# Two hybrid transformer blocks with gating, convolution, attention, FFN and linear recurrence

A Trainium2 kernel in Tile, and a series of changes to it. Each change is traced through the code, then its result is given.

The kernel keeps most activations feature-major in groups of four [128, 512] tiles and streams the packed weights chunk by chunk through `w_load` and `w_split`. Each operand of a projection is split into a high and a low F32R part, and `mm3` sums three products of them in PSUM. PSUM holds two tags of four banks each: "mm" mainly for the `project` calls and "aux" mainly for norms, scores, transposes and attention outputs. Attention heads and most norms are Python generators that `tick` advances between matmuls by a credit budget, and that order fixes the order of first writes within each tag. Tile supplies the semaphores and gives each tile a slot at its first write.

## The inputs

The reference program's inputs, by name, type and shape:

~~~text
x: float32 [1, 512, 1024]
ln1_g: float32 [1, 1024]
w_in: float32 [1, 1024, 6656]
b_gate: float32 [1, 3, 1024]
sg_ln_g: float32 [1, 512]
sg_ln_b: float32 [1, 512]
sg_w: float32 [1, 8, 128, 128]
sg_b: float32 [1, 8, 128]
w_a_out: float32 [1, 512, 1024]
cv_w: float32 [1, 31, 512]
cv_b: float32 [1, 512]
cv_ln_g: float32 [1, 512]
cv_ln_b: float32 [1, 512]
w_b_out: float32 [1, 512, 1024]
q_norm_g: float32 [1, 64]
k_norm_g: float32 [1, 64]
w_c_out: float32 [1, 512, 1024]
w_out: float32 [1, 1024, 1024]
ln2_g: float32 [1, 1024]
w_up: float32 [1, 1024, 5632]
ffn_conv_w: float32 [1, 3, 5632]
ffn_conv_b: float32 [1, 5632]
w_down: float32 [1, 2816, 1024]
norm_g_2: float32 [1, 1024]
w_in_2: float32 [1, 1024, 6656]
conv_w_2: float32 [1, 4, 1024]
conv_b_2: float32 [1, 1024]
lru_w_a_2: float32 [1, 8, 128, 128]
lru_b_a_2: float32 [1, 1024]
lru_w_x_2: float32 [1, 8, 128, 128]
lru_b_x_2: float32 [1, 1024]
lru_lambda_2: float32 [1, 1024]
attn_sinks_2: float32 [1, 16]
w_rnn_out_2: float32 [1, 1024, 1024]
w_attn_out_2: float32 [1, 1024, 1024]
w_o_2: float32 [1, 1024, 1024]
final_norm_g_2: float32 [1024]
~~~

## The kernel

This version passes the check below.

~~~python
from contextlib import ExitStack
import concourse.bass as bass
import concourse.tile as tile
from concourse import mybir
from concourse._compat import with_exitstack
from concourse.masks import make_identity
F32 = mybir.dt.float32
F32R = mybir.dt.float32r
BF16 = mybir.dt.bfloat16
AF = mybir.ActivationFunctionType
ALU = mybir.AluOpType
P = 128
T = 512
D = 1024
KT = D // P
NT = T // P
NFF = 22
EPS = 1e-6
NEG = -1e30
CONV_LATE = 600
URGENT = 300
CH = 8
C_U, C_V, C_P, C_G = 0, 512, 1024, 1536
C_Q, C_K, C_VV, C_GATE = 2048, 2560, 3072, 3584
B_U, B_GR, B_Q, B_K, B_V, B_GA, B_MR, B_MA = 0, 1024, 2048, 3072, 3328, 3584, 4608, 5632
def _tile_cols(base, m):
    return list(range(base + m * P, base + (m + 1) * P))
def _head_perm(base, m):
    kvp, j = divmod(m, 4)
    h0, h1 = (2 * kvp) * 4 + j, (2 * kvp + 1) * 4 + j
    return [base + h0 * 64 + e for e in range(64)] + [base + h1 * 64 + e for e in range(64)]
def weight_plan():
    plan = []
    def rows(k):
        return list(range(k * P, (k + 1) * P))
    def add(name, ks, cols):
        for k in ks:
            plan.append((name, rows(k), cols))
    K8, K4 = range(8), range(4)
    for base in (C_V, C_VV):
        for k in K8:
            for m in range(4):
                add("w_in", [k], _tile_cols(base, m))
    for m in range(4):
        add("w_in", K8, _tile_cols(C_G, m))
        add("w_in", K8, _tile_cols(C_P, m))
    for base in (C_U, C_Q, C_K):
        for m in range(4):
            add("w_in", K8, _tile_cols(base, m))
    for br, nm in enumerate(("w_a_out", "w_b_out")):
        for m in range(8):
            add("w_in", K8, _tile_cols(C_GATE + br * D, m))
            add(nm, K4, _tile_cols(0, m))
        for m in range(8 if br == 0 else 0):
            add("w_in", K8, _tile_cols(C_GATE + 2 * D, m))
    for m in range(8):
        add("w_c_out", K4, _tile_cols(0, m))
    for m in range(8):
        add("w_out", K8, _tile_cols(0, m))
    for m in range(NFF):
        add("w_up", K8, _tile_cols(0, m))
        add("w_up", K8, _tile_cols(0, m + NFF))
    for m in range(8):
        add("w_down", range(NFF), _tile_cols(0, m))
    for k in K8:
        for m in range(2):
            add("w_in_2", [k], _tile_cols(B_V, m))
    for m in range(2):
        add("w_in_2", K8, _tile_cols(B_K, m))
    for base in (B_Q, B_GA):
        for m in range(8):
            add("w_in_2", K8, _head_perm(base, m))
    for m in range(9):
        if m < 8:
            add("w_in_2", K8, _tile_cols(B_U, m))
            add("w_in_2", K8, _tile_cols(B_GR, m))
        if m > 0:
            plan.append(("lru_w_a_2", m - 1, None))
            plan.append(("lru_w_x_2", m - 1, None))
    for m in range(8):
        add("w_in_2", K8, _tile_cols(B_MR, m))
        add("w_rnn_out_2", K8, _tile_cols(0, m))
    for m in range(8):
        add("w_in_2", K8, _tile_cols(B_MA, m))
        for k in K8:
            plan.append(("w_attn_out_2", _head_perm(0, k), _tile_cols(0, m)))
    for m in range(8):
        add("w_o_2", K8, _tile_cols(0, m))
    return plan
N_CHUNK = len(weight_plan()) // CH
_PRM = [
    ("ln1_g", 8), ("b_gate", 24), ("cv_w", 124), ("cv_b", 4), ("cv_ln_g", 4), ("cv_ln_b", 4),
    ("q_norm_g", 1), ("k_norm_g", 1), ("ln2_g", 8), ("ffn_conv_w", 132), ("ffn_conv_b", 44),
    ("norm_g_2", 8), ("conv_w_2", 32), ("conv_b_2", 8), ("lru_b_a_2", 8), ("lru_b_x_2", 8),
    ("lru_lambda_2", 8), ("final_norm_g_2", 8),
]
PO, _n = {}, 0
for _k, _c in _PRM:
    PO[_k] = _n
    _n += _c
N_PRM = _n
@with_exitstack
def tile_hybrid_two_block(ctx, tc, xT, wts, prm_d, row_d, sgw_d, rope_d, sink_d, out):
    nc = tc.nc
    V, A, G, PE = nc.vector, nc.scalar, nc.gpsimd, nc.tensor
    const = ctx.enter_context(tc.tile_pool(name="const", bufs=1))
    wp = ctx.enter_context(tc.tile_pool(name="wp", bufs=3))
    pm = ctx.enter_context(tc.tile_pool(name="pm", bufs=4, space=bass.MemoryType.PSUM))
    cnt = [0]
    def nm(s):
        cnt[0] += 1
        return f"{s}{cnt[0]}"
    def bank(tag="mm"):
        return pm.tile([P, 512], F32, tag=tag, name=nm(tag))
    raw, conv = {}, {}
    def w_load(c):
        if c < N_CHUNK and c not in raw:
            raw[c] = wp.tile([P, CH * P], F32, tag="raw", bufs=2, name=f"raw{c}")
            if c == 0:
                for q in (slice(0, 512), slice(512, 1024)):
                    nc.sync.dma_start(out=raw[c][:, q], in_=wts[c][:, q])
            else:
                nc.sync.dma_start(out=raw[c], in_=wts[c])
    def w_split(c):
        if c < N_CHUNK and c not in conv:
            w_load(c)
            if c < N_CHUNK - 5:
                h = wp.tile([P, CH * P], F32R, tag="wh", name=f"wh{c}")
                l = wp.tile([P, CH * P], F32R, tag="wl", name=f"wl{c}")
            else:
                g = grp()
                h, l = (g[:, q : q + 2].rearrange("p a b -> p (a b)") for q in (0, 2))
            step = 512 if c == 0 else CH * P
            for o in range(0, CH * P, step):
                if c == 0 and o == 0:
                    V.tensor_copy(out=h[:, o : o + step], in_=raw[c][:, o : o + step])
                else:
                    A.copy(out=h[:, o : o + step], in_=raw[c][:, o : o + step])
                V.tensor_tensor(
                    out=l[:, o : o + step], in0=raw[c][:, o : o + step],
                    in1=h[:, o : o + step].bitcast(F32), op=ALU.subtract,
                )
            conv[c] = (h, l)
    wpos = [0]
    def take(n, width=P):
        res = []
        for _ in range(n * P // width):
            c, o = divmod(wpos[0], CH)
            if o == 0 or not res:
                for cc in range(c, c + 3):
                    w_split(cc)
                for cc in range(c, c + 5):
                    w_load(cc)
            h, l = conv[c]
            res.append((h[:, o * P : o * P + width], l[:, o * P : o * P + width]))
            wpos[0] += width // P
        return res
    lanes, clk = {"a": [], "b": []}, {"t": 0, "credit": 0.0, "rate": 1.0, "a": 2, "b": 1}
    def add_bg(gen, lane="a"):
        task = [gen, 0, lane]
        lanes[lane].append(task)
        return task
    def step(task):
        cost, delay = next(task[0], (0, None))
        if delay is None:
            lanes[task[2]].remove(task)
        else:
            task[1] = clk["t"] + delay
        clk["credit"] -= cost
    def tick():
        clk["t"] += 1
        clk["credit"] = min(clk["credit"] + clk["rate"], 2 * clk["rate"] + 1)
        while clk["credit"] > 0:
            todo = [x for k in lanes for x in lanes[k][: clk[k]] if x[1] <= clk["t"]]
            if not todo:
                break
            step(todo[0])
    def finish(*tasks):
        for task in tasks:
            while task in lanes[task[2]]:
                step(task)
    spool = ctx.enter_context(tc.tile_pool(name="sums", bufs=1))
    dp = ctx.enter_context(tc.tile_pool(name="dram", bufs=1, space=bass.MemoryType.DRAM))
    spill = [dp.tile([P, T], F32, name=f"spill{m}") for m in range(KT)]
    prm = const.tile([P, N_PRM], F32, name="prm")
    n0 = PO["b_gate"]
    prm0 = const.tile([P, n0], F32, name="prm0")
    A.dma_start(out=prm0, in_=prm_d[:, 0:n0])
    S2 = spool.tile([P, T], F32, name="S2")
    warm = S2[:, 0 : T // 2].bitcast(BF16)
    V.memset(warm, 0.0)
    zero = const.tile([P, 1], F32, name="zero")
    V.memset(zero, 0.0)
    A.activation(S2[:, T - 1 : T], zero, AF.Identity)
    onesD = const.tile([P, P], F32, name="onesD")
    V.memset(onesD, 1.0 / D)
    onesDr = const.tile([P, P], F32R, name="onesDr")
    V.tensor_copy(out=onesDr, in_=onesD)
    ident = const.tile([P, P], F32, name="ident")
    make_identity(nc, ident)
    eps = const.tile([P, 8], F32, name="eps")
    for i in range(8):
        V.memset(eps[:, i : i + 1], (i + 1) * EPS)
    gp = ctx.enter_context(tc.tile_pool(name="gp", bufs=14))
    def grp(dt=F32R):
        return gp.tile([P, 4, T], dt, tag="g", name=nm("g"))
    class Area:
        def __init__(self, name, **bufs):
            self.es = ExitStack()
            self.pool = self.es.enter_context(tc.tile_pool(name=name, bufs=1, reuse_waits="tile"))
            self.bufs = bufs
        def tile(self, shape, dt=F32, tag="t"):
            return self.pool.tile(shape, dt, tag=tag, bufs=self.bufs[tag], name=nm(tag))
        def tmp(self, dt=F32):
            return self.tile([P, T], dt)
        def close(self):
            self.es.close()
    area = [None]
    def tmp(dt=F32):
        return area[0].tmp(dt)
    def urgent():
        return tc.high_priority(offset=URGENT)
    def pr(name, i=0):
        c = PO[name] + i
        return prm0[:, c : c + 1] if c < n0 else prm[:, c : c + 1]
    def split(src, h, l, eng="a"):
        if eng == "a":
            A.copy(out=h, in_=src)
        else:
            V.tensor_copy(out=h, in_=src)
        V.tensor_tensor(out=l, in0=src, in1=h.bitcast(F32), op=ALU.subtract)
    def mm3(ps, l, r, start, stop):
        (lh, ll), (rh, rl) = l, r
        PE.matmul(ps, lhsT=lh, rhs=rh, start=start, stop=False)
        PE.matmul(ps, lhsT=lh, rhs=rl, start=False, stop=False)
        PE.matmul(ps, lhsT=ll, rhs=rh, start=False, stop=stop)
    def project(acts, n=None, tag="mm"):
        n = n or len(acts)
        ps = bank(tag)
        w = take(n)
        for k in range(n):
            mm3(ps, w[k], acts[k], k == 0, k == n - 1)
            if k % 4 == 3:
                tick()
        return ps
    def split_eps(src, h, l, times=1):
        A.activation(h, src, AF.Identity, bias=eps[:, times - 1 : times])
        V.scalar_tensor_tensor(
            out=l, in0=src, scalar=times * EPS, in1=h.bitcast(F32), op0=ALU.add, op1=ALU.subtract
        )
    def rsqrt(y, v, scale=1.0, tag="t"):
        A.activation(y, v, AF.Abs_reciprocal_sqrt, scale=scale)
        t = area[0].tile([P, v.shape[-1]], F32, tag)[0 : v.shape[0]]
        V.scalar_tensor_tensor(out=t, in0=y, scalar=-0.5 * scale, in1=y, op0=ALU.mult, op1=ALU.mult)
        V.tensor_tensor(out=t, in0=t, in1=v, op=ALU.mult)
        V.scalar_tensor_tensor(out=y, in0=t, scalar=1.5, in1=y, op0=ALU.add, op1=ALU.mult)
    def mean_sq(S, tok=False, tag="aux", times=8):
        n = S.shape[-1]
        sh, sl = tmp(F32R)[:, 0:n], tmp(F32R)[:, 0:n]
        if times:
            split_eps(S, sh, sl, times)
        else:
            split(S, sh, sl)
        ps = bank(tag)[:, 0:n]
        PE.matmul(ps, lhsT=onesDr, rhs=sh, start=True, stop=False)
        PE.matmul(ps, lhsT=onesDr, rhs=sl, start=False, stop=True)
        if not tok:
            return ps, None
        pt = bank(tag)
        for i in range(NT):
            c = slice(i * P, (i + 1) * P)
            PE.matmul(pt[:, 2 * i : 2 * i + 2], lhsT=sh[:, c], rhs=onesDr[:, 0:2], start=True, stop=False)
            PE.matmul(pt[:, 2 * i : 2 * i + 2], lhsT=sl[:, c], rhs=onesDr[:, 0:2], start=False, stop=True)
        return ps, pt
    def rms_r(ps):
        y = tmp()[:, 0 : ps.shape[-1]]
        rsqrt(y, ps)
        return y
    def rms_tok(pt):
        y = area[0].tile([P, 2 * NT], F32, "s")
        rsqrt(y, pt[:, 0 : 2 * NT], tag="s")
        return y
    def columns(R, tag="aux"):
        ps = bank(tag)
        for i in range(NT):
            PE.transpose(ps[:, i * P : (i + 1) * P], R[:, i * P : (i + 1) * P], ident)
        y = area[0].tile([P, NT], F32, "s")
        V.tensor_copy(out=y, in_=ps[:, 0:T:P])
        return y
    def scaled_parts(x, g, h, l):
        first = A.activation(h, x, AF.Identity, scale=g)
        V.scalar_tensor_tensor(
            out=l, in0=x, scalar=g, in1=h.bitcast(F32), op0=ALU.mult, op1=ALU.subtract
        )
        return first
    def pieces(hs, ls):
        return [(hs[k // 4][:, k % 4], ls[k // 4][:, k % 4]) for k in range(4 * len(hs))]
    def split_all(srcs):
        res = pieces([grp() for _ in srcs], [grp() for _ in srcs])
        for k, (h, l) in enumerate(res):
            split(srcs[k // 4][:, k % 4], h, l)
        return res
    def accumulate_sq(S, x, first):
        if first:
            A.activation(S, x, AF.Square)
        else:
            sq = tmp()[:, 0 : x.shape[-1]]
            A.activation(sq, x, AF.Square)
            V.tensor_tensor(out=S, in0=S, in1=sq, op=ALU.add)
    area[0] = Area("b1", t=15, s=6, B=4, stat=1, sel=1, selb=1, zeros=1)
    ps = bank("aux")
    for _ in range(8):
        PE.matmul(ps, lhsT=warm[:, 0:P], rhs=warm, start=True, stop=True)
    xs = [grp(F32), grp(F32)]
    for k in range(KT):
        nc.sync.dma_start(out=xs[k // 4][:, k % 4], in_=xT[k])
        if k < 2:
            w_load(k)
    nc.sync.dma_start(out=prm[:, n0:], in_=prm_d[:, n0:])
    xs = [xs[k // 4][:, k % 4] for k in range(KT)]
    xgH, xgL = [grp(), grp()], [grp(), grp()]
    xg = pieces(xgH, xgL)
    S = tmp()
    hH, hL = [grp(), grp()], [grp(), grp()]
    hh = pieces(hH, hL)
    vv = grp(F32)
    rt = {}
    def normed():
        ps, pt = mean_sq(S, tok=True)
        rt["tok"] = rms_tok(pt)
        R0 = rms_r(ps)
        for j in range(KT):
            hf = tmp()
            V.scalar_tensor_tensor(
                out=hf, in0=xs[j], scalar=pr("ln1_g", j), in1=R0, op0=ALU.mult, op1=ALU.mult
            )
            split(hf, *hh[j])
    for k in range(2):
        first = scaled_parts(xs[k], pr("ln1_g", k), *xg[k])
        with tc.issue_after(first.ins):
            if k == 0:
                w_split(0)
            accumulate_sq(S, xs[k], k == 0)
    pvs = []
    for which in range(2):
        pv = [bank(("mm", "aux")[which]) for _ in range(NT)]
        pvs.append(pv)
        for k in range(KT):
            (w,) = take(4, 512)
            cols = [slice(t * P, (t + 1) * P) for t in range(NT)]
            if which == 0 and k == 0:
                for i, (a, b) in enumerate(((0, 0), (0, 1), (1, 0))):
                    for t in range(NT):
                        PE.matmul(pv[t], lhsT=xg[k][a][:, cols[t]], rhs=w[b], start=i == 0, stop=False)
            else:
                for t in range(NT):
                    mm3(pv[t], (xg[k][0][:, cols[t]], xg[k][1][:, cols[t]]), w, k == 0, k == KT - 1)
            if which == 0 and k + 2 < KT:
                scaled_parts(xs[k + 2], pr("ln1_g", k + 2), *xg[k + 2])
                accumulate_sq(S, xs[k + 2], False)
            if which == 0 and k == KT - 1:
                normed()
    sgw = grp(F32)[:, 0:2].rearrange("p a b -> p (a b)")
    nc.sync.dma_start(out=sgw, in_=sgw_d)
    row = grp(F32)[:, 0:3].rearrange("p a b -> p (a b)")
    nc.sync.dma_start(out=row, in_=row_d)
    st = area[0].tile([P, 4 * NT], F32, "stat")
    vs = grp(F32)
    for t in range(NT):
        A.activation(
            vs[:, t], pvs[0][t], AF.Gelu_apprx_tanh, scale=rt["tok"][:, 2 * t : 2 * t + 1],
            accum_out=st[:, t : t + 1],
        )
    for t in range(NT):
        r = rt["tok"][:, 2 * t : 2 * t + 1]
        A.activation(vv[:, t], pvs[1][t], AF.Identity, scale=r)
    def sg_norm():
        for g in range(8):
            c = slice(g * P, (g + 1) * P)
            G.affine_select(
                out=sgw[:, c], in_=sgw[:, c], compare_op=ALU.is_ge, fill=0.0, base=0,
                pattern=[[1, P]], channel_multiplier=-1,
            )
        V.tensor_scalar(out=st[:, 0:NT], in0=st[:, 0:NT], scalar1=1.0 / 512, scalar2=None, op0=ALU.mult)
        for t in range(NT):
            v = vs[:, t]
            V.tensor_scalar(out=v, in0=v, scalar1=st[:, t : t + 1], scalar2=None, op0=ALU.subtract)
            sq = tmp()
            A.activation(sq, v, AF.Square, accum_out=st[:, NT + t : NT + t + 1])
            yield 0.4, 0
        rs = st[:, 2 * NT : 3 * NT]
        V.tensor_scalar(
            out=st[:, NT : 2 * NT], in0=st[:, NT : 2 * NT], scalar1=1.0 / 512, scalar2=EPS, op0=ALU.mult, op1=ALU.add
        )
        rsqrt(rs, st[:, NT : 2 * NT], tag="s")
        yield 0.5, 0
        for t in range(NT):
            v = vs[:, t]
            V.scalar_tensor_tensor(
                out=v, in0=v, scalar=rs[:, t : t + 1], in1=row[:, 0:T], op0=ALU.mult, op1=ALU.mult
            )
            V.tensor_tensor(out=v, in0=v, in1=row[:, T : 2 * T], op=ALU.add)
            yield 1.3, 0
    norm_task = add_bg(sg_norm())
    cin, acc = grp(F32), grp(F32)
    def conv31(i):
        c, a = cin[:, i], acc[:, i]
        A.activation(a, c, AF.Identity, scale=pr("cv_w", 30 * 4 + i), bias=pr("cv_b", i))
        with tc.high_priority(offset=-CONV_LATE):
            for d in range(1, 31):
                V.scalar_tensor_tensor(
                    out=a[:, d:T], in0=c[:, 0 : T - d], scalar=pr("cv_w", (30 - d) * 4 + i), in1=a[:, d:T],
                    op0=ALU.mult, op1=ALU.add,
                )
    clk.update(rate=1.6)
    for i in range(4):
        ps = project(hh)
        sg = tmp()
        A.activation(sg, ps, AF.Sigmoid)
        ps = project(hh)
        V.tensor_tensor(out=cin[:, i], in0=sg, in1=ps, op=ALU.mult)
        conv31(i)
    us = grp(F32)
    for m in range(4):
        ps = project(hh)
        A.activation(us[:, m], ps, AF.Gelu_apprx_tanh)
    finish(norm_task)
    ya4 = grp(F32)
    def sg_mix():
        pss = [bank("aux") for _ in range(4)]
        for m in range(4):
            for c in range(NT):
                for e in range(2):
                    g = 2 * m + e
                    PE.matmul(
                        pss[m][e * 64 : e * 64 + 64, c * P : (c + 1) * P], lhsT=vs[:, c, g * 64 : g * 64 + 64],
                        rhs=sgw[:, g * P : (g + 1) * P], start=True, stop=True,
                    )
        for m in range(4):
            ya = ya4[:, m].rearrange("p (c t) -> p c t", c=NT)
            bs = row[:, 2 * T + m * P : 2 * T + (m + 1) * P].unsqueeze(1).to_broadcast([P, NT, P])
            V.tensor_tensor(out=ya, in0=pss[m].rearrange("p (c t) -> p c t", c=NT), in1=bs, op=ALU.add)
            V.tensor_tensor(out=ya4[:, m], in0=ya4[:, m], in1=us[:, m], op=ALU.mult)
            yield 1.3, 0
    mix_task = add_bg(sg_mix())
    selD = tmp()
    V.memset(selD, 0.0)
    for j in range(4):
        V.memset(selD[0:64, 10 * j : 10 * j + 1], 1.0 / 64)
        V.memset(selD[64:128, 10 * j + 1 : 10 * j + 2], 1.0 / 64)
    sel = area[0].tile([P, 32], F32R, "sel")
    V.tensor_copy(out=sel, in_=selD[:, 0:32])
    selB = area[0].tile([P, 4, P], F32R, "selb")
    zeros = area[0].tile([P, T], F32, "zeros")
    V.memset(zeros, 0.0)
    selBf = tmp()
    V.memset(selBf, 0.0)
    for base in (0, 32):
        blk = selBf[base : base + 8]
        V.memset(blk, 1.0)
        blk = blk.rearrange("p (a b) -> p a b", a=4)
        G.affine_select(
            out=blk, in_=blk, compare_op=ALU.is_ge, fill=0.0, base=0, pattern=[[P, 4], [1, P]],
            channel_multiplier=-64,
        )
        G.affine_select(
            out=blk, in_=blk, compare_op=ALU.is_ge, fill=0.0, base=63, pattern=[[-P, 4], [-1, P]],
            channel_multiplier=64,
        )
    V.tensor_copy(out=selB, in_=selBf.rearrange("p (a b) -> p a b", a=4))
    def qk_norm(f, gname, scale):
        parts = []
        for j in range(4):
            sq = tmp()
            A.activation(sq, f[:, j], AF.Square)
            sh, sl = tmp(F32R), tmp(F32R)
            split_eps(sq, sh, sl)
            parts.append((sh, sl))
            yield 1.02, 0
            if j % 2 == 1:
                yield 0, 2
                if j == 1:
                    pss = bank("aux")
                for i in (j - 1, j):
                    s8 = sel[:, 8 * i : 8 * i + 8]
                    PE.matmul(pss[0:8], lhsT=s8, rhs=parts[i][0], start=i == 0, stop=False)
                    PE.matmul(pss[0:8], lhsT=s8, rhs=parts[i][1], start=False, stop=i == 3)
        r2 = tmp(F32R)
        A.copy(out=r2, in_=zeros)
        with urgent():
            y = tmp()
            rsqrt(y[0:8], pss[0:8])
            if scale != 1.0:
                V.tensor_scalar(out=y[0:8], in0=y[0:8], scalar1=scale, scalar2=None, op0=ALU.mult)
            A.copy(out=r2[0:8], in_=y[0:8])
            V.tensor_tensor(out=r2[32:40], in0=y[0:8], in1=r2[0:8].bitcast(F32), op=ALU.subtract)
        yield 3.5, 5
        for j in range(4):
            ps = bank("aux")
            PE.matmul(ps, lhsT=selB[:, j], rhs=r2, start=True, stop=True)
            V.scalar_tensor_tensor(
                out=f[:, j], in0=f[:, j], scalar=pr(gname), in1=ps, op0=ALU.mult, op1=ALU.mult
            )
            yield 0.66, 0
    fq, fk = grp(F32), grp(F32)
    heads, ready = [], []
    def queue_heads():
        yield from qk_norm(fq, "q_norm_g", 0.125)
        while len(ready) < 2:
            yield 0, 1
        yield from qk_norm(fk, "k_norm_g", 1.0)
        heads.extend(add_bg(attention(m)) for m in range(4))
    for f in (fq, fk):
        for m in range(4):
            A.copy(out=f[:, m], in_=project(hh))
        ready.append(f)
        if f is fq:
            qk_task = add_bg(queue_heads())
    def high_low(f, r, o, g):
        A.copy(out=g[r], in_=f[r])
        V.tensor_tensor(out=g[o], in0=f[r], in1=g[r].bitcast(F32), op=ALU.subtract)
    def low_high(g, r, o, g2):
        A.copy(out=g2[o], in_=g[r].bitcast(F32))
        A.copy(out=g2[r], in_=g[o].bitcast(F32))
    yc = []
    offs = [0, 128, 384, 768]
    betas, done = {}, set()
    def attention(m):
        def beta(m):
            if m not in betas:
                betas[m] = [area[0].tile([P, 1280], F32, "B") for _ in range(2)]
            return betas[m]
        goes = [[[(m, 3)], [(m, 2), (m, 0)]]]
        if m % 2 == 0:
            goes.append([[(m, 1), (m + 1, 1)]])
        beta(m)
        for tiles in goes:
            z = []
            for blocks in tiles:
                pss, c0 = [bank("aux") for _ in range(2)], 0
                for mm, i in blocks:
                    cx = (i + 1) * P
                    for e in range(2):
                        r = slice(e * 64, e * 64 + 64)
                        z.append((mm, i, e, pss[e][:, c0 : c0 + cx]))
                        PE.matmul(
                            z[-1][-1], lhsT=fq[r, mm, i * P : cx], rhs=fk[r, mm, 0:cx], start=True, stop=True
                        )
                    c0 += cx
            for mm, i, e, ps in z:
                cx = (i + 1) * P
                qs = slice(i * P, cx)
                F, R = tmp(), tmp()
                Bi = beta(mm)[e][:, offs[i] : offs[i] + cx]
                A.activation(F[:, 0:cx], ps, AF.Sigmoid, scale=-1.0)
                A.activation(Bi, ps, AF.Sigmoid)
                for x, fill in ((F[:, qs], 1.0), (Bi[:, qs], 0.0)):
                    G.affine_select(
                        out=x, in_=x, compare_op=ALU.is_gt, fill=fill, base=0, pattern=[[-1, P]],
                        channel_multiplier=1,
                    )
                V.tensor_tensor_scan(
                    out=R[:, 0:cx][:, ::-1], data0=F[:, 0:cx][:, ::-1], data1=zero.to_broadcast([P, cx]),
                    initial=1.0, op0=ALU.mult, op1=ALU.add,
                )
                V.tensor_tensor(out=Bi[:, 0 : cx - 1], in0=Bi[:, 0 : cx - 1], in1=R[:, 1:cx], op=ALU.mult)
                yield 0.2 + 0.27 * (i + 1), 0
        if m % 2 == 0:
            done.add(m + 1)
        while m % 2 and m not in done:
            yield 0, 1
        Bs = betas[m]
        yield 0, 1
        parts = {}
        for j in range(NT):
            n = (NT - j) * P
            for e in range(2):
                ps = bank("aux")
                for i in range(j, NT):
                    PE.transpose(
                        ps[:, (i - j) * P : (i - j + 1) * P],
                        Bs[e][:, offs[i] + j * P : offs[i] + (j + 1) * P], ident,
                    )
                parts[j, e] = tmp()[:, 0:n]
                if e == 0:
                    A.copy(out=parts[j, e], in_=ps[:, 0:n])
                else:
                    V.tensor_copy(out=parts[j, e], in_=ps[:, 0:n])
            yield 0.1 + 0.13 * (NT - j), 1
        po = bank("aux")
        for j in range(NT):
            for e in range(2):
                PE.matmul(
                    po[e * 64 : e * 64 + 64, j * P : T], lhsT=vv[:, j, m * P + e * 64 : m * P + e * 64 + 64],
                    rhs=parts[j, e], start=j == 0, stop=j == NT - 1,
                )
        if not yc:
            yc.append(grp(F32))
        A.copy(out=yc[0][:, m], in_=po)
        yield 0, 0
    def cv_norm():
        def mean2(tiles, times):
            s = tmp()
            V.tensor_tensor(out=s, in0=tiles[0], in1=tiles[1], op=ALU.add)
            V.tensor_tensor(out=s, in0=s, in1=tiles[2], op=ALU.add)
            V.tensor_tensor(out=s, in0=s, in1=tiles[3], op=ALU.add)
            return mean_sq(s, times=times)[0]
        ts = [acc[:, i] for i in range(4)]
        ps = mean2(ts, 0)
        yield 4.08, 0
        for i in range(4):
            V.scalar_tensor_tensor(out=ts[i], in0=ps, scalar=-2.0, in1=ts[i], op0=ALU.mult, op1=ALU.add)
        sqs = []
        for i in range(4):
            sqs.append(tmp())
            A.activation(sqs[i], ts[i], AF.Square)
        yield 2.4, 0
        ps = mean2(sqs, 4)
        r = tmp()
        rsqrt(r, ps, 2.0)
        yield 8.16, 0
        for i in range(4):
            V.tensor_tensor(out=ts[i], in0=ts[i], in1=r, op=ALU.mult)
            sg = tmp()
            A.activation(sg, ts[i], AF.Sigmoid, scale=pr("cv_ln_g", i), bias=pr("cv_ln_b", i))
            V.tensor_scalar(
                out=ts[i], in0=ts[i], scalar1=pr("cv_ln_g", i), scalar2=pr("cv_ln_b", i),
                op0=ALU.mult, op1=ALU.add,
            )
            V.tensor_tensor(out=ts[i], in0=ts[i], in1=sg, op=ALU.mult)
            yield 1.6, 0
    finish(mix_task)
    mg = [grp(F32), grp(F32)]
    mg = [mg[m // 4][:, m % 4] for m in range(KT)]
    clk.update(rate=1.7)
    def gate(m, br, sg):
        A.activation(sg, project(hh), AF.Sigmoid, bias=pr("b_gate", br * 8 + m))
        return sg
    for br, y in enumerate((ya4, acc)):
        if br == 1:
            finish(cv_task)
        ys = split_all([y])
        for m in range(KT):
            sg = gate(m, br, tmp())
            ps = project(ys)
            if br == 0:
                V.tensor_tensor(out=mg[m], in0=sg, in1=ps, op=ALU.mult)
            else:
                V.tensor_tensor(out=sg, in0=sg, in1=ps, op=ALU.mult)
                V.tensor_tensor(out=mg[m], in0=mg[m], in1=sg, op=ALU.add)
        if br == 0:
            cv_task = add_bg(cv_norm(), "b")
            sgs = [grp(F32), grp(F32)]
            sgs = [gate(m, 2, sgs[m // 4][:, m % 4]) for m in range(KT)]
    finish(qk_task)
    finish(*heads)
    ys = split_all(yc)
    mgs = pieces([grp(), grp()], [grp(), grp()])
    for m in range(KT):
        ps = project(ys)
        V.tensor_tensor(out=sgs[m], in0=sgs[m], in1=ps, op=ALU.mult)
        V.tensor_tensor(out=mg[m], in0=mg[m], in1=sgs[m], op=ALU.add)
        split(mg[m], *mgs[m])
    area[0].close()
    area[0] = Area("ffn", t=12, s=6, g=3)
    def residual(ps, res, x, g, parts, S, m, scale=None):
        V.tensor_tensor(out=x, in0=ps, in1=res, op=ALU.add)
        scaled_parts(x, g, *parts)
        accumulate_sq(S, x, m == 0)
    X = [grp(F32), grp(F32)]
    X = [X[m // 4][:, m % 4] for m in range(KT)]
    xg = pieces([grp(), grp()], [grp(), grp()])
    S = tmp()
    xres = []
    for m in range(KT):
        x = tmp()
        nc.sync.dma_start(out=x, in_=xT[m])
        ps = project(mgs)
        residual(ps, x, X[m], pr("ln2_g", m), xg[m], S, m)
    with urgent():
        R1 = rms_r(mean_sq(S)[0])
    h2 = pieces([grp(), grp()], [grp(), grp()])
    def norm2():
        for k in range(KT):
            hf = tmp()
            V.scalar_tensor_tensor(
                out=hf, in0=X[k], scalar=pr("ln2_g", k), in1=R1, op0=ALU.mult, op1=ALU.mult
            )
            split(hf, *h2[k])
            yield 1.3, 0
    norm_task = add_bg(norm2())
    clk.update(rate=0.7)
    EARLY = 4
    ffs = []
    def up_conv(m, early):
        y, a = project(xg if early else h2), tmp()
        if early:
            ps, y = y, tmp()
            V.tensor_tensor(out=y, in0=ps, in1=R1, op=ALU.mult)
        A.activation(a, y, AF.Identity, scale=pr("ffn_conv_w", 88 + m), bias=pr("ffn_conv_b", m))
        for d in (1, 2):
            V.scalar_tensor_tensor(
                out=a[:, d:T], in0=y[:, 0 : T - d], scalar=pr("ffn_conv_w", (2 - d) * 44 + m), in1=a[:, d:T],
                op0=ALU.mult, op1=ALU.add,
            )
        return a
    cur = []
    for m in range(NFF):
        if m == EARLY:
            finish(norm_task)
        a = up_conv(m, m < EARLY)
        A.activation(a, a, AF.Silu)
        b = up_conv(m + NFF, m < EARLY)
        V.tensor_tensor(out=a, in0=a, in1=b, op=ALU.mult)
        if not cur:
            ng = len(ffs) // 2
            cur = [area[0].tile([P, 4, T], F32R, "g") if ng < 3 else grp()]
            cur = [cur[0][:, q] for q in range(4)]
        h, l = cur.pop(0), cur.pop(0)
        split(a, h, l)
        ffs.append((h, l))
    xg3 = pieces([grp(), grp()], [grp(), grp()])
    S = S2
    for m in range(KT):
        ps = project(ffs)
        residual(ps, X[m], X[m], pr("norm_g_2", m), xg3[m], S, m)
        nc.sync.dma_start(out=spill[m], in_=X[m])
    area[0].close()
    area[0] = Area("b2", t=12, s=24, v=1, vd=1, p=4, u=6, rope=2, mask=1, sink=1, s8=3)
    VV = area[0].tile([P, NT, 256], F32, "v")
    pv = [bank("aux") for _ in range(NT)]
    for k in range(KT):
        (w,) = take(2, 256)
        for t in range(NT):
            c = slice(t * P, (t + 1) * P)
            mm3(pv[t][:, 0:256], (xg3[k][0][:, c], xg3[k][1][:, c]), w, k == 0, k == KT - 1)
    cos, sin = area[0].tile([P, T], F32, "rope"), area[0].tile([P, T], F32, "rope")
    nc.sync.dma_start(out=cos, in_=rope_d[0])
    nc.sync.dma_start(out=sin, in_=rope_d[1])
    sink = area[0].tile([P, 16], F32, "sink")
    nc.sync.dma_start(out=sink, in_=sink_d)
    mask = area[0].tile([P, 3, P], F32, "mask")
    V.memset(mask, 0.0)
    for i, (w, fill) in enumerate(((-1, 8 * NEG), (-1, 1.0), (1, 1.0))):
        G.affine_select(
            out=mask[:, i], in_=mask[:, i], compare_op=ALU.is_ge, fill=fill, base=0, pattern=[[w, P]],
            channel_multiplier=-w,
        )
    with urgent():
        R2 = rms_r(mean_sq(S, tag="mm")[0])
        V.tensor_tensor(out=cos, in0=cos, in1=R2, op=ALU.mult)
        V.tensor_tensor(out=sin, in0=sin, in1=R2, op=ALU.mult)
    lam = prm[:, PO["lru_lambda_2"] : PO["lru_lambda_2"] + 8]
    sp4, hb = area[0].tile([P, 8], F32, "s8"), area[0].tile([P, 16], F32, "s8")
    def softplus():
        def s8():
            return area[0].tile([P, 8], F32, "s")
        ab, e, z, w, q = s8(), s8(), s8(), s8(), s8()
        V.tensor_scalar(out=ab, in0=lam, scalar1=-1.0, scalar2=None, op0=ALU.mult)
        V.tensor_tensor(out=ab, in0=ab, in1=lam, op=ALU.min)
        A.activation(e, ab, AF.Exp)
        V.tensor_scalar(out=z, in0=e, scalar1=2.0, scalar2=None, op0=ALU.add)
        V.reciprocal(out=z, in_=z)
        V.tensor_tensor(out=z, in0=z, in1=e, op=ALU.mult)
        V.tensor_tensor(out=w, in0=z, in1=z, op=ALU.mult)
        V.tensor_scalar(out=q, in0=w, scalar1=1.0 / 19, scalar2=1.0 / 17, op0=ALU.mult, op1=ALU.add)
        for d in (15, 13, 11, 9, 7, 5, 3, 1):
            V.tensor_tensor(out=q, in0=q, in1=w, op=ALU.mult)
            V.tensor_scalar(out=q, in0=q, scalar1=1.0 / d, scalar2=None, op0=ALU.add)
        V.tensor_tensor(out=q, in0=q, in1=z, op=ALU.mult)
        V.tensor_scalar(out=q, in0=q, scalar1=8.0, scalar2=None, op0=ALU.mult)
        V.tensor_scalar(out=sp4, in0=lam, scalar1=-4.0, scalar2=0.0, op0=ALU.mult, op1=ALU.max)
        V.tensor_tensor(out=sp4, in0=sp4, in1=q, op=ALU.add)
        V.tensor_scalar(
            out=hb, in0=prm[:, PO["lru_b_a_2"] : PO["lru_b_a_2"] + 16], scalar1=0.5, scalar2=None, op0=ALU.mult
        )
    softplus()
    h3 = pieces([grp(), grp()], [grp(), grp()])
    def norm3():
        for k in range(KT):
            hf = tmp()
            V.scalar_tensor_tensor(
                out=hf, in0=X[k], scalar=pr("norm_g_2", k), in1=R2, op0=ALU.mult, op1=ALU.mult
            )
            split(hf, *h3[k])
            yield 1.3, 0
    norm_task = add_bg(norm3())
    clk.update(rate=0.70)
    def rope(ps):
        f, sh = tmp(), tmp()
        V.stream_shuffle(sh, ps, [i + 8 if i < 8 else i - 8 if i < 16 else i for i in range(32)])
        V.tensor_tensor(out=f, in0=ps, in1=cos, op=ALU.mult)
        V.tensor_tensor(out=sh, in0=sh, in1=sin, op=ALU.mult)
        V.tensor_tensor(out=f, in0=f, in1=sh, op=ALU.add)
        return f
    lo, hi = slice(0, 64), slice(64, 128)
    KS = [grp(), grp()]
    for kvp in range(2):
        f = rope(project(xg3))
        if kvp == 0:
            rtok = columns(R2, "mm")
        for e, (r, o) in enumerate(((lo, hi), (hi, lo))):
            high_low(f, r, o, KS[kvp][:, 2 * e])
            low_high(KS[kvp][:, 2 * e], r, o, KS[kvp][:, 2 * e + 1])
    for t in range(NT):
        A.activation(VV[:, t], pv[t][:, 0:256], AF.Identity, scale=rtok[:, t : t + 1])
    VD = area[0].tile([P, NT - 1, 256], F32, "vd")
    V.tensor_tensor(out=VD, in0=VV[:, 0 : NT - 1], in1=VV[:, 1:NT], op=ALU.subtract)
    ya = []
    def window_attention(kvp, n):
        nk = P if n == 0 else 2 * P
        qs = slice(n * P, (n + 1) * P)
        ks = slice((n + 1) * P - nk, (n + 1) * P)
        prs = []
        for e in range(2):
            kv = 2 * kvp + e
            S4 = area[0].tile([P, 4, P], F32, "p")
            prs.append(S4)
            m4, nm4, es, sm = (area[0].tile([P, 4], F32, "s") for _ in range(4))
            per = T // nk
            for j0 in range(0, 4, per):
                ps = bank("aux")
                for d in range(per):
                    z, q = ps[:, d * nk : (d + 1) * nk], QS[kv][:, j0 + d, qs]
                    PE.matmul(z, lhsT=q, rhs=KS[kvp][:, 2 * e, ks], start=True, stop=False)
                    PE.matmul(z, lhsT=q, rhs=KS[kvp][:, 2 * e + 1, ks], start=False, stop=True)
                z = ps.rearrange("p (d k) -> p d k", d=per)
                x = S4[:, j0 : j0 + per]
                if n == 0:
                    V.tensor_tensor(out=x, in0=z, in1=mask[:, 0:1].to_broadcast([P, 4, P]), op=ALU.add)
                else:
                    A.copy(out=x, in_=z[:, :, P:nk])
                    V.copy_predicated(x, mask[:, 1:2].bitcast(mybir.dt.int32).to_broadcast([P, 2, P]), z[:, :, 0:P])
                yield 0.5, 0
            V.tensor_reduce(out=m4, in_=S4, axis=mybir.AxisListType.X, op=ALU.max)
            sk = sink[:, kv * 4 : kv * 4 + 4]
            V.scalar_tensor_tensor(out=m4, in0=m4, scalar=0.125, in1=sk, op0=ALU.mult, op1=ALU.max)
            V.tensor_scalar(out=nm4, in0=m4, scalar1=-1.0, scalar2=None, op0=ALU.mult)
            V.tensor_tensor(out=es, in0=sk, in1=m4, op=ALU.subtract)
            A.activation(es, es, AF.Exp)
            for j in range(4):
                A.activation(
                    S4[:, j], S4[:, j], AF.Exp, scale=0.125, bias=nm4[:, j : j + 1], accum_out=sm[:, j : j + 1]
                )
            yield 0.95, 1
            V.tensor_tensor(out=sm, in0=sm, in1=es, op=ALU.add)
            V.reciprocal(out=sm, in_=sm)
            V.tensor_tensor(out=S4, in0=S4, in1=sm.unsqueeze(2).to_broadcast([P, 4, P]), op=ALU.mult)
            yield 0.9, e
        own, prev = [tmp(), tmp()], []
        for e in range(2):
            ps = bank("aux")
            for j in range(4):
                PE.transpose(ps[:, j * P : (j + 1) * P], prs[e][:, j], ident)
            A.copy(out=own[e], in_=ps)
            if n > 0:
                prev.append(tmp())
                V.tensor_tensor(
                    out=prev[e].rearrange("p (a b) -> p a b", a=4), in0=ps.rearrange("p (a b) -> p a b", a=4),
                    in1=mask[:, 2:3].to_broadcast([P, 4, P]), op=ALU.mult,
                )
        yield 1.4 if n else 0.1, 2
        po = bank("aux")
        sums = [(VV[:, n], own)] + ([(VD[:, n - 1], prev)] if n else [])
        for i, (v, w) in enumerate(sums):
            for e in range(2):
                f = kvp * P + e * 64
                PE.matmul(
                    po[e * 64 : e * 64 + 64], lhsT=v[:, f : f + 64], rhs=w[e], start=i == 0, stop=i == len(sums) - 1
                )
        y = ya[kvp][:, :, qs]
        V.scalar_tensor_tensor(
            out=y, in0=po.rearrange("p (a b) -> p a b", a=4), scalar=0.5, in1=y, op0=ALU.mult, op1=ALU.mult
        )
        yield 0.66, 5
    def silu2(ps, out):
        t = tmp()
        A.activation(t, ps, AF.Tanh, scale=0.5)
        V.scalar_tensor_tensor(out=out, in0=t, scalar=1.0, in1=ps, op0=ALU.add, op1=ALU.mult)
    QS = [grp() for _ in range(4)]
    for kvp in range(2):
        for j in range(4):
            f = rope(project(xg3))
            high_low(f, lo, hi, QS[2 * kvp][:, j])
            high_low(f, hi, lo, QS[2 * kvp + 1][:, j])
    finish(norm_task)
    clk.update(rate=1.05)
    units = []
    for kvp in range(2):
        ya.append(grp(F32))
        for j in range(4):
            silu2(project(h3), ya[kvp][:, j])
        units += [add_bg(window_attention(kvp, n)) for n in range(NT)]
    yr = [grp(F32), grp(F32)]
    def lru(m, u, uh, ul):
        ps, pi = project([(uh, ul)]), project([(uh, ul)])
        t, i, v = tmp(), tmp(), tmp()
        A.activation(t, ps, AF.Tanh, scale=0.5, bias=hb[:, m : m + 1])
        A.activation(i, pi, AF.Tanh, scale=0.5, bias=hb[:, 8 + m : 9 + m])
        V.tensor_scalar(out=t, in0=t, scalar1=1.0, scalar2=sp4[:, m : m + 1], op0=ALU.add, op1=ALU.mult)
        a = tmp()
        A.activation(a, t, AF.Exp, scale=-1.0)
        A.activation(t, t, AF.Tanh)
        V.tensor_tensor(out=v, in0=a, in1=a, op=ALU.mult)
        V.scalar_tensor_tensor(out=v, in0=v, scalar=1.0, in1=t, op0=ALU.add, op1=ALU.mult)
        V.scalar_tensor_tensor(out=i, in0=i, scalar=1.0, in1=u, op0=ALU.add, op1=ALU.mult)
        return m, a, v, i
    def recurrence(pair):
        for m, a, v, i in pair:
            A.activation(v, v, AF.Sqrt, scale=1.0 / 16)
        for m, a, v, i in pair:
            V.tensor_tensor(out=v, in0=v, in1=i, op=ALU.mult)
            V.tensor_tensor_scan(out=a, data0=a, data1=v, initial=0.0, op0=ALU.mult, op1=ALU.add)
            y = yr[m // 4][:, m % 4]
            V.tensor_tensor(out=y, in0=y, in1=a, op=ALU.mult)
    late, pair = None, []
    clk.update(rate=0.40)
    for m in range(9):
        if m < 8:
            ps = project(h3)
            with urgent():
                u = area[0].tile([P, T], F32, "u")
                A.activation(u, ps, AF.Identity, scale=pr("conv_w_2", 24 + m), bias=pr("conv_b_2", m))
                for d in (1, 2, 3):
                    V.scalar_tensor_tensor(
                        out=u[:, d:T], in0=ps[:, 0 : T - d], scalar=pr("conv_w_2", (3 - d) * 8 + m), in1=u[:, d:T],
                        op0=ALU.mult, op1=ALU.add,
                    )
                uh, ul = area[0].tile([P, T], F32R, "u"), area[0].tile([P, T], F32R, "u")
                split(u, uh, ul)
            silu2(project(h3), yr[m // 4][:, m % 4])
        if late:
            pair.append(lru(*late))
            if len(pair) == 2:
                recurrence(pair)
                pair = []
        late = (m, u, uh, ul)
    clk.update(rate=1.65)
    mg = [grp(F32), grp(F32)]
    mg = [mg[m // 4][:, m % 4] for m in range(KT)]
    for br in range(2):
        if br == 1:
            finish(*units)
        ys = split_all(yr if br == 0 else ya)
        if br == 1:
            mgs = pieces([grp(), grp()], [grp(), grp()])
        for m in range(KT):
            t = tmp()
            A.activation(t, project(h3), AF.Tanh, scale=0.5)
            ps = project(ys)
            if br == 0:
                V.scalar_tensor_tensor(out=mg[m], in0=t, scalar=1.0, in1=ps, op0=ALU.add, op1=ALU.mult)
            else:
                V.scalar_tensor_tensor(out=t, in0=t, scalar=1.0, in1=ps, op0=ALU.add, op1=ALU.mult)
                V.tensor_tensor(out=mg[m], in0=mg[m], in1=t, op=ALU.add)
                split(mg[m], *mgs[m])
    X = [grp(F32), grp(F32)]
    for m in range(KT):
        nc.sync.dma_start(out=X[m // 4][:, m % 4], in_=spill[m])
    ws = [take(KT) for _ in range(KT)]
    S, whole = tmp(), 5
    steps = [(m, slice(0, T)) for m in range(whole)]
    steps += [(m, c) for c in (slice(0, T // 2), slice(T // 2, T)) for m in range(whole, KT)]
    for m, c in steps:
        ps = bank()[:, c]
        for k in range(KT):
            mm3(ps, ws[m][k], (mgs[k][0][:, c], mgs[k][1][:, c]), k == 0, k == KT - 1)
        x = X[m // 4][:, m % 4, c]
        V.scalar_tensor_tensor(out=x, in0=ps, scalar=0.5, in1=x, op0=ALU.mult, op1=ALU.add)
        if m < KT - 1:
            accumulate_sq(S[:, c], x, m == 0)
        else:
            sq = tmp()[:, c]
            A.activation(sq, x, AF.Square)
        V.tensor_scalar(out=x, in0=x, scalar1=pr("final_norm_g_2", m), scalar2=None, op0=ALU.mult)
        if m == KT - 2:
            sh, sl = tmp(F32R)[:, c], tmp(F32R)[:, c]
            split_eps(S[:, c], sh, sl, 8)
        if m < KT - 1:
            continue
        ps = bank("aux")[:, c]
        PE.matmul(ps, lhsT=onesDr, rhs=sh, start=True, stop=False)
        PE.matmul(ps, lhsT=onesDr, rhs=sl, start=False, stop=False)
        PE.matmul(ps, lhsT=onesD, rhs=sq, start=False, stop=True)
        with urgent():
            R3 = rms_r(ps)
        for m in range(0, KT, 2):
            y = area[0].tile([P, 2, T // 2], F32)
            x = X[m // 4][:, m % 4 : m % 4 + 2, c]
            V.tensor_tensor(out=y, in0=x, in1=R3.unsqueeze(1).to_broadcast([P, 2, T // 2]), op=ALU.mult)
            (nc.sync if m % 4 else A).dma_start(out=out[m : m + 2, :, c].rearrange("a p t -> p a t"), in_=y)
    area[0].close()
    assert wpos[0] == CH * N_CHUNK
def _pack(inp):
    import numpy as np
    f32 = np.float32
    a = {k: np.asarray(v) for k, v in inp.items()}
    w = np.empty((N_CHUNK, P, CH, P), f32)
    for i, (name, r, c) in enumerate(weight_plan()):
        src = a[name][0]
        w[i // CH, :, i % CH] = src[r] if c is None else src[r[0] : r[-1] + 1, c[0] : c[-1] + 1] if (
            r[-1] - r[0] == P - 1 and c[-1] - c[0] == P - 1
        ) else src[np.ix_(r, c)]
    cols = []
    for name, n in _PRM:
        v = a[name].reshape(-1)
        v = np.concatenate([v, v]) if v.size == 64 else v
        cols.append(v.reshape(n, P).T)
    def wide(v):
        return np.broadcast_to(v.reshape(1, -1), (P, v.size))
    sgb = np.repeat(a["sg_b"][0].reshape(4, 2, P), 64, axis=1).transpose(1, 0, 2).reshape(P, 4 * P)
    row = np.concatenate([wide(a["sg_ln_g"]), wide(a["sg_ln_b"]), sgb], axis=1)
    pos = np.arange(T, dtype=f32)
    inv = f32(500000.0) ** (-np.arange(0, 16, 2, dtype=f32) / f32(16))
    ang = (pos[:, None] * inv[None, :]).astype(f32)
    co, si = np.cos(ang).T.astype(f32), np.sin(ang).T.astype(f32)
    cos, sin = np.ones((P, T), f32), np.zeros((P, T), f32)
    for b in (0, 64):
        cos[b : b + 8] = cos[b + 8 : b + 16] = co
        sin[b : b + 8] = -si
        sin[b + 8 : b + 16] = si
    arrays = dict(
        xT=a["x"][0].T.reshape(KT, P, T), wts=w.reshape(N_CHUNK, P, CH * P), prm=np.concatenate(cols, axis=1),
        row=row, sgw=a["sg_w"][0].transpose(2, 0, 1).reshape(P, 8 * P), rope=np.stack([cos, sin]),
        sink=wide(a["attn_sinks_2"]),
    )
    return {k: np.ascontiguousarray(v, dtype=f32) for k, v in arrays.items()}
def kernel(**inputs):
    import concourse.bacc as bacc
    import numpy as np
    from concourse.bass_utils import run_bass_kernel_spmd
    arrays = {f"in_{k}": v for k, v in _pack(inputs).items()}
    nc = bacc.Bacc("TRN2", target_bir_lowering=False, num_devices=1)
    args = {
        k[3:]: nc.dram_tensor(k, v.shape, mybir.dt.from_np(v.dtype), kind="ExternalInput").ap()
        for k, v in arrays.items()
    }
    out = nc.dram_tensor("out", (KT, P, T), F32, kind="ExternalOutput").ap()
    with tile.TileContext(nc) as tc:
        tile_hybrid_two_block(
            tc, args["xT"], args["wts"], args["prm"], args["row"], args["sgw"], args["rope"], args["sink"], out
        )
    r = run_bass_kernel_spmd(nc, [arrays], core_ids=[0])
    got = r.results[0]["out"]
    return np.ascontiguousarray(got.reshape(D, T).T).reshape(1, T, D)
~~~

## The check

Each version is built for the chip and then run in the instruction-level simulator with its race detector on. The run must end, and the outputs must be finite and agree with the reference within bounds. A version can fail by a data race (a PSUM bank conflict among them), a semaphore race, a deadlock, NaN or inf, wrong values, a read of memory that it has not written, or a refusal by the build. The simulator fills memory that was never written with NaN and refuses most reads of bytes that still belong to an earlier tile. Tile gives a tile its slot at its first write; tiles of one tag take their slots in the order in which the code first writes them, while other ready work may be reordered; a deadlock over slots is found when the kernel is built.

## Change 1, to the kernel above

~~~diff
--- before.py
+++ after.py
@@ -524,36 +524,28 @@
         A.copy(out=g2[r], in_=g[o].bitcast(F32))
     yc = []
     offs = [0, 128, 384, 768]
-    betas, done = {}, set()
     def attention(m):
-        def beta(m):
-            if m not in betas:
-                betas[m] = [area[0].tile([P, 1280], F32, "B") for _ in range(2)]
-            return betas[m]
-        goes = [[[(m, 3)], [(m, 2), (m, 0)]]]
-        if m % 2 == 0:
-            goes.append([[(m, 1), (m + 1, 1)]])
-        beta(m)
-        for tiles in goes:
-            z = []
+        Bs = [area[0].tile([P, 1280], F32, "B") for _ in range(2)]
+        for tiles in (((3,), (2, 0)), ((1,),)):
+            z = {}
             for blocks in tiles:
                 pss, c0 = [bank("aux") for _ in range(2)], 0
-                for mm, i in blocks:
+                for i in blocks:
                     cx = (i + 1) * P
                     for e in range(2):
                         r = slice(e * 64, e * 64 + 64)
-                        z.append((mm, i, e, pss[e][:, c0 : c0 + cx]))
+                        z[i, e] = pss[e][:, c0 : c0 + cx]
                         PE.matmul(
-                            z[-1][-1], lhsT=fq[r, mm, i * P : cx], rhs=fk[r, mm, 0:cx], start=True, stop=True
+                            z[i, e], lhsT=fq[r, m, i * P : cx], rhs=fk[r, m, 0:cx], start=True, stop=True
                         )
                     c0 += cx
-            for mm, i, e, ps in z:
+            for i, e in z:
                 cx = (i + 1) * P
                 qs = slice(i * P, cx)
                 F, R = tmp(), tmp()
-                Bi = beta(mm)[e][:, offs[i] : offs[i] + cx]
-                A.activation(F[:, 0:cx], ps, AF.Sigmoid, scale=-1.0)
-                A.activation(Bi, ps, AF.Sigmoid)
+                Bi = Bs[e][:, offs[i] : offs[i] + cx]
+                A.activation(F[:, 0:cx], z[i, e], AF.Sigmoid, scale=-1.0)
+                A.activation(Bi, z[i, e], AF.Sigmoid)
                 for x, fill in ((F[:, qs], 1.0), (Bi[:, qs], 0.0)):
                     G.affine_select(
                         out=x, in_=x, compare_op=ALU.is_gt, fill=fill, base=0, pattern=[[-1, P]],
@@ -565,11 +557,6 @@
                 )
                 V.tensor_tensor(out=Bi[:, 0 : cx - 1], in0=Bi[:, 0 : cx - 1], in1=R[:, 1:cx], op=ALU.mult)
                 yield 0.2 + 0.27 * (i + 1), 0
-        if m % 2 == 0:
-            done.add(m + 1)
-        while m % 2 and m not in done:
-            yield 0, 1
-        Bs = betas[m]
         yield 0, 1
         parts = {}
         for j in range(NT):
~~~

Each `attention(m)` now allocates its own `Bs` pair and computes its own block 1, replacing the `betas`/`done` arrangement in which an even head did that block for its odd neighbour too. Two things are to be checked: whether every column of `Bs` that the transposes read is written by the same head, and whether the "t", "B" and "aux" slots suffice for two heads interleaved.

The blocks are 128, 256, 384 and 512 columns wide, and `offs` places them at 0, 128, 384 and 768, filling all 1280 columns. `tiles` covers blocks 3, 2, 0 and then 1, and every `Bi` is a slice of the `Bs` made in this call. The transposes read `offs[i] + j * P` only for `i` from `j` up, inside block `i`, after that loop. Each head reads what it wrote.

`lanes["a"][:2]` steps two heads, so "B" needs 2 * 2 of 4 slots. Score yields have delay 0, so the younger head starts only while the older sleeps, holding no bank. The younger writes four banks and reads `(3, 0)` before its first yield: three stay held, one is free, and each transpose bank is copied out before the next. The older keeps 8 `parts` in "t". The younger's scores cost 7.0, against a credit cap of 4.4 and 1.7 per tick, so it adds at most 2 before `po` reads those 8. With `F` and `R` the two heads need 12 of 15 slots; `sg` and `cv_norm` use "t" as in the kernel above, and the one "aux" bank that `cv_norm` holds over a yield is read by in-place updates of `acc`, which need no slot.

Verdict: it passes the check.

Result: the version passed the check.

## Change 2, on top of change 1

~~~diff
--- before.py
+++ after.py
@@ -433,15 +433,14 @@
                 for e in range(2):
                     g = 2 * m + e
                     PE.matmul(
-                        pss[m][e * 64 : e * 64 + 64, c * P : (c + 1) * P], lhsT=vs[:, c, g * 64 : g * 64 + 64],
+                        ps[e * 64 : e * 64 + 64, c * P : (c + 1) * P], lhsT=vs[:, c, g * 64 : g * 64 + 64],
                         rhs=sgw[:, g * P : (g + 1) * P], start=True, stop=True,
                     )
-        for m in range(4):
             ya = ya4[:, m].rearrange("p (c t) -> p c t", c=NT)
             bs = row[:, 2 * T + m * P : 2 * T + (m + 1) * P].unsqueeze(1).to_broadcast([P, NT, P])
-            V.tensor_tensor(out=ya, in0=pss[m].rearrange("p (c t) -> p c t", c=NT), in1=bs, op=ALU.add)
+            V.tensor_tensor(out=ya, in0=ps.rearrange("p (c t) -> p c t", c=NT), in1=bs, op=ALU.add)
             V.tensor_tensor(out=ya4[:, m], in0=ya4[:, m], in1=us[:, m], op=ALU.mult)
-            yield 1.3, 0
+            yield 1.3, 1
     mix_task = add_bg(sg_mix())
     selD = tmp()
     V.memset(selD, 0.0)
@@ -524,28 +523,37 @@
         A.copy(out=g2[r], in_=g[o].bitcast(F32))
     yc = []
     offs = [0, 128, 384, 768]
+    shared = {}
+    def scores(banks, m, i, c0):
+        cx = (i + 1) * P
+        z = [ps[:, c0 : c0 + cx] for ps in banks]
+        for e in range(2):
+            r = slice(e * 64, e * 64 + 64)
+            PE.matmul(z[e], lhsT=fq[r, m, i * P : cx], rhs=fk[r, m, 0:cx], start=True, stop=True)
+        return z
     def attention(m):
         Bs = [area[0].tile([P, 1280], F32, "B") for _ in range(2)]
-        for tiles in (((3,), (2, 0)), ((1,),)):
+        for blocks in ((3, 2, 0), (1,)):
             z = {}
-            for blocks in tiles:
-                pss, c0 = [bank("aux") for _ in range(2)], 0
-                for i in blocks:
-                    cx = (i + 1) * P
-                    for e in range(2):
-                        r = slice(e * 64, e * 64 + 64)
-                        z[i, e] = pss[e][:, c0 : c0 + cx]
-                        PE.matmul(
-                            z[i, e], lhsT=fq[r, m, i * P : cx], rhs=fk[r, m, 0:cx], start=True, stop=True
-                        )
-                    c0 += cx
-            for i, e in z:
+            if blocks[0] == 3:
+                one, two = ([bank("aux") for _ in range(2)] for _ in range(2))
+                z[3] = scores(one, m, 3, 0)
+                z[2] = scores(two, m, 2, 0)
+                z[0] = scores(two, m, 0, 384)
+            elif m % 2 == 0:
+                both = [bank("aux") for _ in range(2)]
+                z[1], shared[m + 1] = scores(both, m, 1, 0), scores(both, m + 1, 1, 256)
+            else:
+                while m not in shared:
+                    yield 0, 1
+                z[1] = shared.pop(m)
+            for i, e in ((i, e) for i in z for e in range(2)):
                 cx = (i + 1) * P
                 qs = slice(i * P, cx)
                 F, R = tmp(), tmp()
                 Bi = Bs[e][:, offs[i] : offs[i] + cx]
-                A.activation(F[:, 0:cx], z[i, e], AF.Sigmoid, scale=-1.0)
-                A.activation(Bi, z[i, e], AF.Sigmoid)
+                A.activation(F[:, 0:cx], z[i][e], AF.Sigmoid, scale=-1.0)
+                A.activation(Bi, z[i][e], AF.Sigmoid)
                 for x, fill in ((F[:, qs], 1.0), (Bi[:, qs], 0.0)):
                     G.affine_select(
                         out=x, in_=x, compare_op=ALU.is_gt, fill=fill, base=0, pattern=[[-1, P]],
~~~

`sg_mix` now does matmuls and addition per `m` through `ps`, and `attention` gets block 1 scores through `scores` and `shared`, an even head computing them for its odd neighbour. Two things are to be checked: whether `ps` in `sg_mix` names a bank it may write until each addition has read it, and whether "aux" banks held through `shared` are released without a slot cycle.

`sg_mix` binds no `ps`, so the name is the enclosing function's: the "mm" bank of the last `ps = project(hh)` in the `us` loop. It is rebound only after `finish(mix_task)`, and `pss`, never written, takes no slot. For each `m`, eight matmuls fill that bank, `V.tensor_tensor` reads it, and Tile holds the next `m`'s matmuls until then. This place holds.

Head 0's `both` fills two of four "aux" slots; its columns 256 to 511 sit in `shared[1]` for head 1's last pass. At `yield 0, 1` head 0 sleeps and head 1 writes `one` and `two`. Head 1's items through `(2, 1)` cost 4.58 and credit is capped at 4.4, so the tick ends with block 0 unread in both `two` banks. All four slots are held.

The next step is head 0's, and its `PE.transpose` needs another bank. The held banks wait for head 1's later items, whose first sigmoid writes `F`, a "t" tile. The code first writes that `F` after `parts[0, 0]`, also "t", which is copied from the bank without a slot. The circle closes.

Verdict: it deadlocks.

Result: the version deadlocked.

~~~text
DeadlockException: Deadlock detected!
Tile aux188_1933 (needed by I-1934, InstMatmult from kernel.py::575) is waiting for a slot of tag 'aux' of pool 'pm' (bufs=4); all of that tag's slots are held by aux170_1842, aux171_1843, aux182_1893, aux183_1894.
Tile wh41_2150 (needed by I-2152, InstTensorCopy from kernel.py::138) is waiting for a slot of tag 'wh' of pool 'wp' (bufs=3); all of that tag's slots are held by wh38_1871, wh39_1996, wh40_2086.
Tile mm233_2149 (needed by I-2156, InstMatmult from kernel.py::234) is waiting for a slot of tag 'mm' of pool 'pm' (bufs=4); all of that tag's slots are held by mm177_1870, mm194_1958, mm202_1995, mm219_2085.
Tile raw43_2154 (needed by I-2155, InstDMACopy from kernel.py::123) is waiting for a slot of tag 'raw' of pool 'wp' (bufs=2); all of that tag's slots are held by raw41_2000, raw42_2090.
[cut]
~~~

## Change 3, on top of change 1

~~~diff
--- before.py
+++ after.py
@@ -347,14 +347,9 @@
         pvs.append(pv)
         for k in range(KT):
             (w,) = take(4, 512)
-            cols = [slice(t * P, (t + 1) * P) for t in range(NT)]
-            if which == 0 and k == 0:
-                for i, (a, b) in enumerate(((0, 0), (0, 1), (1, 0))):
-                    for t in range(NT):
-                        PE.matmul(pv[t], lhsT=xg[k][a][:, cols[t]], rhs=w[b], start=i == 0, stop=False)
-            else:
-                for t in range(NT):
-                    mm3(pv[t], (xg[k][0][:, cols[t]], xg[k][1][:, cols[t]]), w, k == 0, k == KT - 1)
+            for t in range(NT):
+                c = slice(t * P, (t + 1) * P)
+                mm3(pv[t], (xg[k][0][:, c], xg[k][1][:, c]), w, k == 0, k == KT - 1)
             if which == 0 and k + 2 < KT:
                 scaled_parts(xs[k + 2], pr("ln1_g", k + 2), *xg[k + 2])
                 accumulate_sq(S, xs[k + 2], False)
@@ -524,28 +519,37 @@
         A.copy(out=g2[r], in_=g[o].bitcast(F32))
     yc = []
     offs = [0, 128, 384, 768]
+    shared = {}
+    def scores(banks, m, i, c0):
+        cx = (i + 1) * P
+        z = [ps[:, c0 : c0 + cx] for ps in banks]
+        for e in range(2):
+            r = slice(e * 64, e * 64 + 64)
+            PE.matmul(z[e], lhsT=fq[r, m, i * P : cx], rhs=fk[r, m, 0:cx], start=True, stop=True)
+        return z
     def attention(m):
         Bs = [area[0].tile([P, 1280], F32, "B") for _ in range(2)]
-        for tiles in (((3,), (2, 0)), ((1,),)):
+        for blocks in ((3, 2, 0), (1,)):
             z = {}
-            for blocks in tiles:
-                pss, c0 = [bank("aux") for _ in range(2)], 0
-                for i in blocks:
-                    cx = (i + 1) * P
-                    for e in range(2):
-                        r = slice(e * 64, e * 64 + 64)
-                        z[i, e] = pss[e][:, c0 : c0 + cx]
-                        PE.matmul(
-                            z[i, e], lhsT=fq[r, m, i * P : cx], rhs=fk[r, m, 0:cx], start=True, stop=True
-                        )
-                    c0 += cx
-            for i, e in z:
+            if blocks[0] == 3:
+                one, two = ([bank("aux") for _ in range(2)] for _ in range(2))
+                z[3] = scores(one, m, 3, 0)
+                z[2] = scores(two, m, 2, 0)
+                z[0] = scores(two, m, 0, 384)
+            elif m % 2 == 0:
+                both = [bank("aux") for _ in range(2)]
+                z[1], shared[m + 1] = scores(both, m, 1, 0), scores(both, m + 1, 1, 256)
+            else:
+                while m not in shared:
+                    yield 0, 1
+                z[1] = shared.pop(m)
+            for i, e in ((i, e) for i in z for e in range(2)):
                 cx = (i + 1) * P
                 qs = slice(i * P, cx)
                 F, R = tmp(), tmp()
                 Bi = Bs[e][:, offs[i] : offs[i] + cx]
-                A.activation(F[:, 0:cx], z[i, e], AF.Sigmoid, scale=-1.0)
-                A.activation(Bi, z[i, e], AF.Sigmoid)
+                A.activation(F[:, 0:cx], z[i][e], AF.Sigmoid, scale=-1.0)
+                A.activation(Bi, z[i][e], AF.Sigmoid)
                 for x, fill in ((F[:, qs], 1.0), (Bi[:, qs], 0.0)):
                     G.affine_select(
                         out=x, in_=x, compare_op=ALU.is_gt, fill=fill, base=0, pattern=[[-1, P]],
~~~

The first projection step issues its products through `mm3` per `pv[t]` like the others, and an even head computes block 1 scores for its odd neighbour through `scores` and `shared`. Two things are to be checked: whether each `pv[t]` accumulates all its products under a single start, and whether "aux" banks kept in `shared` are released without waiting on a tile queued behind them.

`mm3` issues three matmuls into `pv[t]`, and only the first at `k == 0` gets `start`. Each `pv[t]` is its own bank, so its 8 * 3 = 24 products accumulate under one start; the Trainium skill's page "PSUM — Partial Sum Buffer" limits what a start clears to its own bank. This place holds.

When head 0 reaches block 1, `both` takes two of the four "aux" slots. Half of each bank is kept in `shared[1]`, to be read only after head 1's blocks 3, 2 and 0. Head 0 sleeps at `yield 0, 1`, and head 1 writes `one` and `two`. Four of its items cost 1.28 + 1.28 + 1.01 + 1.01 = 4.58, above the credit cap of 4.4, so block 0 in the two banks of `two` is still unread when head 0 steps again.

Head 0 now transposes into a fresh `bank("aux")`, with 2 + 2 slots held. They are freed by sigmoids of head 1 whose `F` tiles follow `parts[0, 0]` in the order of tag "t". `parts[0, 0]` is filled from the waiting bank, so neither side can move.

Verdict: it deadlocks.

Result: the version deadlocked.

~~~text
DeadlockException: Deadlock detected!
Tile aux188_1933 (needed by I-1934, InstMatmult from kernel.py::571) is waiting for a slot of tag 'aux' of pool 'pm' (bufs=4); all of that tag's slots are held by aux170_1842, aux171_1843, aux182_1893, aux183_1894.
Tile wh41_2150 (needed by I-2152, InstTensorCopy from kernel.py::138) is waiting for a slot of tag 'wh' of pool 'wp' (bufs=3); all of that tag's slots are held by wh38_1871, wh39_1996, wh40_2086.
Tile mm233_2149 (needed by I-2156, InstMatmult from kernel.py::234) is waiting for a slot of tag 'mm' of pool 'pm' (bufs=4); all of that tag's slots are held by mm177_1870, mm194_1958, mm202_1995, mm219_2085.
Tile raw43_2154 (needed by I-2155, InstDMACopy from kernel.py::123) is waiting for a slot of tag 'raw' of pool 'wp' (bufs=2); all of that tag's slots are held by raw41_2000, raw42_2090.
[cut]
~~~

## Change 4, on top of change 1

~~~diff
--- before.py
+++ after.py
@@ -524,28 +524,37 @@
         A.copy(out=g2[r], in_=g[o].bitcast(F32))
     yc = []
     offs = [0, 128, 384, 768]
+    shared = {}
+    def scores(banks, m, i, c0):
+        cx = (i + 1) * P
+        z = [ps[:, c0 : c0 + cx] for ps in banks]
+        for e in range(2):
+            r = slice(e * 64, e * 64 + 64)
+            PE.matmul(z[e], lhsT=fq[r, m, i * P : cx], rhs=fk[r, m, 0:cx], start=True, stop=True)
+        return z
     def attention(m):
         Bs = [area[0].tile([P, 1280], F32, "B") for _ in range(2)]
-        for tiles in (((3,), (2, 0)), ((1,),)):
+        for blocks in ((3, 2, 0), (1,)):
             z = {}
-            for blocks in tiles:
-                pss, c0 = [bank("aux") for _ in range(2)], 0
-                for i in blocks:
-                    cx = (i + 1) * P
-                    for e in range(2):
-                        r = slice(e * 64, e * 64 + 64)
-                        z[i, e] = pss[e][:, c0 : c0 + cx]
-                        PE.matmul(
-                            z[i, e], lhsT=fq[r, m, i * P : cx], rhs=fk[r, m, 0:cx], start=True, stop=True
-                        )
-                    c0 += cx
-            for i, e in z:
+            if blocks[0] == 3:
+                one, two = ([bank("aux") for _ in range(2)] for _ in range(2))
+                z[3] = scores(one, m, 3, 0)
+                z[2] = scores(two, m, 2, 0)
+                z[0] = scores(two, m, 0, 384)
+            elif m % 2 == 0:
+                both = [bank("aux") for _ in range(2)]
+                z[1], shared[m + 1] = scores(both, m, 1, 0), scores(both, m + 1, 1, 256)
+            else:
+                while m not in shared:
+                    yield 0, 1
+                z[1] = shared.pop(m)
+            for i, e in ((i, e) for i in z for e in range(2)):
                 cx = (i + 1) * P
                 qs = slice(i * P, cx)
                 F, R = tmp(), tmp()
                 Bi = Bs[e][:, offs[i] : offs[i] + cx]
-                A.activation(F[:, 0:cx], z[i, e], AF.Sigmoid, scale=-1.0)
-                A.activation(Bi, z[i, e], AF.Sigmoid)
+                A.activation(F[:, 0:cx], z[i][e], AF.Sigmoid, scale=-1.0)
+                A.activation(Bi, z[i][e], AF.Sigmoid)
                 for x, fill in ((F[:, qs], 1.0), (Bi[:, qs], 0.0)):
                     G.affine_select(
                         out=x, in_=x, compare_op=ALU.is_gt, fill=fill, base=0, pattern=[[-1, P]],
~~~

An even head now computes the block 1 scores of itself and its odd neighbour into one pair of banks through `scores`, and the neighbour takes its half from `shared`. Two things are to be checked: whether each `z[i][e]` holds the scores of its own head, block and half until its sigmoids have read them, and whether the "aux" slots never wait in a cycle while `shared` banks are held.

`scores` writes head `m`, block `i`, half `e` into `banks[e][:, c0 : c0 + cx]`. Block 3 fills `one`; blocks 2 and 0 take columns 0 to 383 and 384 to 511 of `two`; in `both`, head 0 has 0 to 255 and head 1 has 256 to 511. Nothing overlaps, so every `z[i][e]` keeps its scores while its bank is held.

Those holds fill the tag. `both` keeps two of four "aux" slots until head 1's last pass. Head 0 sleeps at `yield 0, 1`; head 1 then writes `one` and `two` before its first yield. Its items through `(2, 1)` cost 4.58 while credit is capped at 4.4, so `(0, 0)` and `(0, 1)` are left and `two` holds the other two slots.

Head 0 is first in `todo` at the next step and its `PE.transpose` needs a bank. A slot comes free only after more of head 1's items, each of which first writes an `F` of tag "t". In that tag's order `parts[0, 0]` comes first, and its copy reads the bank that cannot be placed. The wait is circular.

Verdict: it deadlocks.

Result: the version deadlocked.

~~~text
DeadlockException: Deadlock detected!
Tile aux188_1933 (needed by I-1934, InstMatmult from kernel.py::576) is waiting for a slot of tag 'aux' of pool 'pm' (bufs=4); all of that tag's slots are held by aux170_1842, aux171_1843, aux182_1893, aux183_1894.
Tile wh41_2150 (needed by I-2152, InstTensorCopy from kernel.py::138) is waiting for a slot of tag 'wh' of pool 'wp' (bufs=3); all of that tag's slots are held by wh38_1871, wh39_1996, wh40_2086.
Tile mm233_2149 (needed by I-2156, InstMatmult from kernel.py::234) is waiting for a slot of tag 'mm' of pool 'pm' (bufs=4); all of that tag's slots are held by mm177_1870, mm194_1958, mm202_1995, mm219_2085.
Tile raw43_2154 (needed by I-2155, InstDMACopy from kernel.py::123) is waiting for a slot of tag 'raw' of pool 'wp' (bufs=2); all of that tag's slots are held by raw41_2000, raw42_2090.
[cut]
~~~
